# A change to a kernel

A Trainium2 kernel in Tile. Each change is traced through the code before it is run; then its result is given, and at the end why.

## The inputs

From the reference program:

~~~python
D_MODEL = 1024
BATCH = 1
SEQ = 1024
DEPTH = 2
BLOCK_Q = 128
EPS = 1e-6
MLA_HEADS = 6
MLA_Q_LORA = 384
MLA_KV_LORA = 256
MLA_NOPE = 64
MLA_ROPE = 32
MLA_V = 64
ROPE_THETA = 10000.0
DSA_HEADS = 5
DSA_DIM = 64
IDX_HEADS = 8
IDX_DIM = 64
DSA_TOPK = 256
SB_HEADS = 5
SB_DIM = 64
REL_BUCKETS = 32
REL_MAX_DIST = 128
D_FF = -(-8 * D_MODEL // (3 * 256)) * 256
PLE_DIM = 256
MIX_WIDTH = MLA_HEADS * MLA_V + DSA_HEADS * DSA_DIM + SB_HEADS * SB_DIM
IN_SPLITS = (MLA_Q_LORA, MLA_KV_LORA, MLA_ROPE,
             DSA_HEADS * DSA_DIM, DSA_DIM, DSA_DIM,
             IDX_HEADS * IDX_DIM, IDX_DIM, IDX_HEADS,
             SB_HEADS * SB_DIM, SB_HEADS * SB_DIM, SB_HEADS * SB_DIM)
D_IN = sum(IN_SPLITS)
kernel_name = "hybrid_mla_dsa_stickbreak_trunk"
_drawn_inputs = setup_inputs
def setup_inputs(seed: int = 0) -> dict:
    key = jax.random.key(seed)
    ks = jax.random.split(key, 18)
    f32 = jnp.float32
    nrm = lambda k, shape, scale: jax.random.normal(k, shape, f32) * scale
    gain = lambda k, shape: 1.0 + 0.05 * jax.random.normal(k, shape, f32)
    return {
        "x": nrm(ks[0], (BATCH, SEQ, D_MODEL), 1.0),
        "p": nrm(ks[1], (DEPTH, BATCH, SEQ, PLE_DIM), 1.0),
        "w_in": nrm(ks[2], (DEPTH, D_MODEL, D_IN), D_MODEL ** -0.5),
        "attn_norm": gain(ks[3], (DEPTH, D_MODEL)),
        "mla_q_norm": gain(ks[4], (DEPTH, MLA_Q_LORA)),
        "mla_w_uq": nrm(ks[5], (DEPTH, MLA_Q_LORA, MLA_HEADS * (MLA_NOPE + MLA_ROPE)), MLA_Q_LORA ** -0.5),
        "mla_kv_norm": gain(ks[6], (DEPTH, MLA_KV_LORA)),
        "mla_w_ukv": nrm(ks[7], (DEPTH, MLA_KV_LORA, MLA_HEADS * (MLA_NOPE + MLA_V)), MLA_KV_LORA ** -0.5),
        "rel_bias": nrm(ks[8], (REL_BUCKETS, DSA_HEADS), 0.5),
        "w_o": nrm(ks[9], (DEPTH, MIX_WIDTH, D_MODEL), MIX_WIDTH ** -0.5),
        "ffn_norm": gain(ks[10], (DEPTH, D_MODEL)),
        "w_gate": nrm(ks[11], (DEPTH, D_MODEL, D_FF), D_MODEL ** -0.5),
        "w_up": nrm(ks[12], (DEPTH, D_MODEL, D_FF), D_MODEL ** -0.5),
        "w_down": nrm(ks[13], (DEPTH, D_FF, D_MODEL), D_FF ** -0.5),
        "ple_norm": gain(ks[14], (DEPTH, D_MODEL)),
        "w_ple_gate": nrm(ks[15], (DEPTH, D_MODEL, D_MODEL), D_MODEL ** -0.5),
        "w_ple_proj": nrm(ks[16], (DEPTH, PLE_DIM, D_MODEL), PLE_DIM ** -0.5),
        "final_norm": gain(ks[17], (D_MODEL,)),
    }
def setup_inputs(seed=0):
    import zlib
    import numpy as np
    out = dict(_drawn_inputs(seed))
    spreads = {}
    factors = {'mla_q_norm': 8.0, 'mla_kv_norm': 6.962, 'ple_norm': 5.027}
    for name, (base, spread) in spreads.items():
        noise = np.random.default_rng([zlib.crc32(name.encode()), seed]).standard_normal(out[name].shape)
        drawn = base * np.exp(spread * noise) if base else spread * noise
        out[name] = __import__('jax').numpy.asarray(drawn.astype(out[name].dtype))
    for name, factor in factors.items():
        out[name] = (out[name] * factor).astype(out[name].dtype)
    return out
~~~

## The kernel

This version passes the check below. Parts that the changes do not touch are left out, as marked.

~~~python
import math
from contextlib import ExitStack
import concourse.bass as bass
import concourse.tile as tile
from concourse import mybir
from concourse._compat import with_exitstack
F32 = mybir.dt.float32
R = mybir.dt.float32r
BF = mybir.dt.bfloat16
I32 = mybir.dt.int32
AF = mybir.ActivationFunctionType
ALU = mybir.AluOpType
AX = mybir.AxisListType
T = 1024
D = 1024
DT = D // 128
NT = T // 128
DEPTH = 2
HALF = 512
F = 2816
FT = F // 128
FG = 4
PLE = 256
TOPK = 256
EPS = 1e-6
NEG = -1e30
BUCKETS = 32
MLA_H, DSA_H, SB_H, IDX_H = 6, 5, 5, 8
O_CQ, O_CKV, O_KR, O_DQ, O_DK, O_DV, O_IQ, O_IK, O_IW, O_SQ, O_SK, O_SV = (
    0, 384, 640, 672, 992, 1056, 1120, 1632, 1696, 1704, 2024, 2344)
D_IN = 2664
MIX_ORDER = (6, 7, 0, 1, 2, 3, 4, 5)
TC_ARGS = {}
MANUAL = {mybir.EngineType.PE}
BUBBLE = 14
LAG = (3, 3)
DENSE = {"in": 1272, "full": 2729, "last": 2123}
ATT = (256, 500)
TOPK_W = (51, 157)
def f32(ap):
    return ap.bitcast(F32)
def weave(main, side, main_total, side_total):
    credit, left, side_left = 0.0, float(main_total), float(side_total)
    live = True
    for w in main:
        if live:
            credit += w * side_left / max(left, 1.0)
            while credit > 0:
                v = next(side, -1)
                if v is None:
                    credit = 0.0
                elif v < 0:
                    live, credit = False, 0.0
                else:
                    credit -= v
                    side_left = max(side_left - v, 0.0)
        left -= w
    if live:
        for v in side:
            assert v is not None
@with_exitstack
def trunk(ctx: ExitStack, tc, x, p, w_in, attn_norm, mla_q_norm, mla_w_uq, mla_kv_norm, mla_w_ukv,
# ... lines 63 to 65 left out
    PE, ACT, DVE, POOL = nc.tensor, nc.scalar, nc.vector, nc.gpsimd
    def pool(name, bufs=1, **kw):
        return ctx.enter_context(tc.tile_pool(name=name, bufs=bufs, **kw))
    const = pool("const")
    wp = pool("wp", 2)
    dp = pool("dp", 2)
    ap = pool("ap", 1)
    sm = pool("sm", 4)
    PS = bass.MemoryType.PSUM
    psS, psT, psO, psD = pool("psS", 2, space=PS), pool("psT", 1, space=PS), pool("psO", 1, space=PS), pool("psD", 2, space=PS)
    dram = pool("dram", 1, space=bass.MemoryType.DRAM)
    def scratch(name, *shape):
        return dram.tile(list(shape), F32, name=name)
    def S_tile():
        return psS.tile([128, 2, HALF], F32, name="S")
    def T_tile():
        return psT.tile([128, HALF], F32, name="T")
    def D_tile():
        return psD.tile([128, HALF], F32, name="D")
    def act_tile(dt=R):
        return dp.tile([128, HALF], dt, name="act", bufs=25)
    def h_tile():
        return dp.tile([128, HALF], F32, name="h", bufs=8)
    def tmp_tile(dt=F32):
        return dp.tile([128, HALF], dt, name="tmp", bufs=4)
    def stage_tile():
        return dp.tile([128, HALF], F32, name="stg", bufs=3)
    def rr_tile():
        return dp.tile([128, HALF], F32, name="rr", bufs=2)
    done = {}
    def counted(g, name):
        done[name] = 0.0
        for w in g:
            done[name] += w or 0
            yield w
    identF = const.tile([128, 128], F32, name="identF")
# ... lines 102 to 104 left out
    identB = const.tile([128, 128], BF, name="identB")
    DVE.tensor_copy(identB, identF)
    flipF = const.tile([128, 128], F32, name="flipF")
# ... lines 108 to 110 left out
    flipR = const.tile([128, 128], R, name="flipR")
    DVE.tensor_copy(flipR, flipF)
    maskF = const.tile([128, 128], F32, name="maskF")
# ... lines 114 to 116 left out
    maskC = const.tile([128, 128], BF, name="maskC")
    DVE.tensor_copy(maskC, maskF)
    maskS = const.tile([128, 128], BF, name="maskS")
# ... lines 120 to 122 left out
    ones = const.tile([128, 1], F32, name="ones")
    DVE.memset(ones, 1.0)
    zeros = const.tile([128, 128], F32, name="zeros")
    DVE.memset(zeros, 0.0)
    s_q = const.tile([128, 1], F32, name="s_q")
    DVE.memset(s_q, 0.125)
    s_qk = const.tile([128, 1], F32, name="s_qk")
    DVE.memset(s_qk, 1.0)
    DVE.memset(s_qk[:64], 0.125)
    swp = const.tile([104, 128], F32, name="swp")
    def load_x(half):
        xt = []
        for t in range(4):
            r = slice((half * 4 + t) * 128, (half * 4 + t + 1) * 128)
            pair = []
            for c in range(2):
                a = act_tile(F32)
                nc.sync.dma_start(a, x[0, r, c * HALF:(c + 1) * HALF])
                pair.append(a)
            xt.append(pair)
        return xt
    xt = load_x(0)
    gains = {}
    GR = 3 * DEPTH * DT + DT + DEPTH * 5
    gall = const.tile([128, GR], F32, name="gall")
    gtmp = tmp_tile()
    r = 0
    for nm, src, k in (("attn", attn_norm, DT), ("ffn", ffn_norm, DT), ("ple", ple_norm, DT),
                       ("q", mla_q_norm, 3), ("kv", mla_kv_norm, 2)):
# ... lines 152 to 161 left out
    def split_w(raw, shape):
        hi = wp.tile(shape, R, name="wh")
        lo = wp.tile(shape, R, name="wl")
        ACT.copy(hi, raw)
        POOL.tensor_tensor(lo, raw, f32(hi), op=ALU.subtract)
        return hi, lo
    def load_cols(segs, kt):
        w = sum(s.shape[1] for s in segs)
        raw = wp.tile([128, kt, w], F32, name="wr", bufs=3)
        c = 0
        for s in segs:
            nc.sync.dma_start(raw[:, :, c:c + s.shape[1]], s.rearrange("(k p) m -> p k m", p=128))
            c += s.shape[1]
        return split_w(raw, [128, kt, w])
    later = []
    def gemm(ps, w, act, kt, m0=0, m=128, first=True, last=True):
        wh, wl = w
        for k in range(kt):
            ah, al = act[k]
            a, b = wh[:, k, m0:m0 + m], wl[:, k, m0:m0 + m]
            PE.matmul(ps, a, ah, start=first and k == 0, stop=False)
            PE.matmul(ps, a, al, start=False, stop=False)
            PE.matmul(ps, b, ah, start=False, stop=last and k == kt - 1)
            yield 3
            if k == 3:
                flush()
    def flush():
        while later:
            later.pop(0)()
    def split(src, hi, lo):
        ACT.copy(hi, src)
        DVE.tensor_sub(lo, src, f32(hi))
    def rstd_of(acc, width, scale=1.0):
# ... lines 195 to 197 left out
        ms = sm.tile([128, 4], F32, name="ms")
        DVE.tensor_scalar(ms, ps[:, :4], 1.0 / width, EPS, op0=ALU.mult, op1=ALU.add)
        y = sm.tile([128, 4], F32, name="rstd")
        a = sm.tile([128, 4], F32, name="rtmp")
        DVE.tensor_scalar(a.bitcast(I32), ms.bitcast(I32), 1, None, op0=ALU.logical_shift_right)
# ... lines 203 to 210 left out
    def replicate(r):
        ps = D_tile()
        for t in range(4):
            PE.transpose(ps[:, t * 128:(t + 1) * 128], r[:, t:t + 1].to_broadcast([128, 128]), identF)
        return ps
    class Norm:
        def __init__(self, n):
            self.n, self.acc, self.src = n, rr_tile(), []
        def tile(self, src):
            if not self.src:
                ACT.activation(self.acc, src, AF.Square)
            else:
                sq = tmp_tile()
                ACT.activation(sq, src, AF.Square)
                POOL.tensor_tensor(self.acc, self.acc, sq, op=ALU.add)
            self.src.append(src)
        def rstd(self, scale=1.0):
            return rstd_of(self.acc, 128 * self.n, scale)
        def split(self, gain, res):
            flush()
            yield BUBBLE
            r = self.rstd()
            yield BUBBLE
            ps = replicate(r)
            rr = rr_tile()
            ACT.copy(rr, ps)
            for d, s in enumerate(self.src):
                y = tmp_tile()
                DVE.scalar_tensor_tensor(y, s, gain[:, d:d + 1], rr, op0=ALU.mult, op1=ALU.mult)
                hi, lo = act_tile(), act_tile()
                split(y, hi, lo)
                res.append((hi, lo))
            yield BUBBLE
    h_d = {i: scratch(f"h{i}", DT, 128, HALF) for i in range(2)}
    sc = {}
    for L in range(DEPTH):
        for i in range(2):
# ... lines 248 to 258 left out
            sc["iw", k] = const.tile([128, 4, 8], F32, name=f"iw{L}{i}")
    tb_d = scratch("tb", DSA_H, 384)
    stored = set()
    def store(dst, src, *key):
        nc.sync.dma_start(dst, src)
        stored.add(key)
    def values(X, dst, *key):
        ps = D_tile()
        for t in range(4):
            PE.transpose(ps[:, t * 128:(t + 1) * 128], X[:, t * 128:(t + 1) * 128], identF)
        v = stage_tile()
        ACT.copy(v.rearrange("p (h t c) -> p t h c", h=2, t=4), ps.rearrange("p (t h c) -> p t h c", h=2, t=4))
        store(dst, v.rearrange("p (h t c) -> p h t c", h=2, t=4), *key)
    def in_projection(L, half, norm):
# ... lines 273 to 275 left out
        for d in range(DT):
            nc.sync.dma_start(h_d[half][d], norm.src[d])
        def proj(X, cols, scale=None, to=None, m=128):
            w = load_cols([w_in[L, :, a:b] for a, b in cols], DT)
            ps = D_tile()
            yield from gemm(ps[:m], w, hn, DT, m=m)
            if scale is None:
                ACT.copy(X[:m], ps[:m])
            else:
                ACT.activation(X[:m], ps[:m], AF.Copy, scale=scale)
            if to is not None:
                kind, j = to
                store(sc[kind, k][j], X, kind, k, j)
        yield from proj(stage_tile(), [(O_DQ + 256, O_DQ + 320), (O_IK, O_IK + 64)], s_qk, ("dq", 2))
        X = tmp_tile()
# ... lines 291 to 310 left out
            yield from proj(stage_tile(), [(O_IQ + 128 * j, O_IQ + 128 * j + 128)], s_q, ("iq", j))
        vcols = [(O_DV, O_DV + 64)] + [(O_SV + 64 * j, O_SV + 64 * j + 64) for j in range(SB_H)]
        for j in range(SB_H):
            if j % 2 == 0:
                X = stage_tile()
# ... lines 316 to 320 left out
        for j in range(2):
            X = h_tile()
            yield from proj(X, [(O_CKV + 128 * j, O_CKV + 128 * j + 128)])
            nkv.tile(X)
        for j in range(3):
            X = h_tile()
            yield from proj(X, [(O_CQ + 128 * j, O_CQ + 128 * j + 128)])
            nq.tile(X)
# ... lines 329 to 342 left out
        for j in range(3):
            for c0, kind in ((0, "mk"), (64, "mv")):
# ... lines 345 to 349 left out
                X = stage_tile()
# ... lines 351 to 357 left out
        for hh in range(MLA_H):
# ... lines 359 to 364 left out
            X = stage_tile()
            DVE.tensor_mul(X, ps, csr)
            store(sc["mq", k][hh], X, "mq", k, hh)
    def layer_rest(L, half):
# ... lines 369 to 379 left out
        for m in range(DT):
# ... lines 381 to 388 left out
            norm.tile(hm)
# ... lines 390 to 393 left out
        for g0 in range(0, FT, FG):
            fs = range(g0, min(g0 + FG, FT))
            act = []
            for f in fs:
# ... lines 398 to 408 left out
                split(t, hi, lo)
                act.append((hi, lo))
            if fs[-1] == FT - 1:
                pr = wp.tile([128, 4, PLE], F32, name="wr", bufs=3)
                nc.sync.dma_start(pr, p[L, 0, half * HALF:(half + 1) * HALF].rearrange("(t p) c -> p t c", p=128))
                for j in range(2):
                    ps = D_tile()
                    for t in range(4):
                        PE.transpose(ps[:, t * 128:(t + 1) * 128], pr[:, t, j * 128:(j + 1) * 128], identF)
                    hi, lo = act_tile(), act_tile()
                    split(ps, hi, lo)
                    pT.append((hi, lo))
            else:
                yield BUBBLE / 2
            for m in range(DT):
                if m % 2 == 0:
                    wd = load_cols([w_down[L, g0 * 128:(fs[-1] + 1) * 128, m * 128:(m + 2) * 128]], len(fs))
                ps = D_tile()
                yield from gemm(ps, wd, act, len(fs), m0=(m % 2) * 128)
                DVE.tensor_add(h[m], h[m], ps)
                if fs[-1] == FT - 1:
                    norm.tile(h[m])
        hn, pp = [], []
        for _ in norm.split(gains["ple", L], hn):
            while len(pp) < (3, 6, DT)[min(len(pp) // 3, 2)]:
                m = len(pp)
                if m % 4 == 0:
                    wj = load_cols([w_ple_proj[L, :, m * 128:(m + 4) * 128]], 2)
                ps = D_tile()
                yield from gemm(ps, wj, pT, 2, m0=(m % 4) * 128)
                e = act_tile(F32)
                ACT.copy(e, ps)
                pp.append(e)
        norm = Norm(DT)
        last = L == DEPTH - 1
        for m in range(DT):
# ... lines 445 to 451 left out
            norm.tile(h[m])
            if last:
                ACT.activation(h[m], h[m], AF.Copy, scale=gains["final"][:, m:m + 1])
        if not last:
            yield from in_projection(L + 1, half, norm)
            return
        yield BUBBLE
        r = norm.rstd()
        for t in range(4):
            for c in range(2):
                ps = D_tile()
                for d in range(4):
                    PE.transpose(ps[:, d * 128:(d + 1) * 128], h[c * 4 + d][:, t * 128:(t + 1) * 128], identF)
                o = act_tile(F32)
                if c:
                    ACT.activation(o, ps, AF.Copy, scale=r[:, t:t + 1])
                else:
                    DVE.tensor_scalar(o, ps, r[:, t:t + 1], None, op0=ALU.mult)
                tt = half * 4 + t
                nc.sync.dma_start(out[0, tt * 128:(tt + 1) * 128, c * HALF:(c + 1) * HALF], o)
                yield 2
    def attention(L, half):
        k = (L, half)
        nk = HALF * (half + 1)
        tiles = [4 * half + i for i in range(4)]
        itiles = [t for t in tiles if t >= 2]
# ... lines 478 to 480 left out
            o += 128 * (t + 1)
        isc = ap.tile([128, 3328], F32, name="isc")
        def have(*keys):
            return all(key in stored for key in keys)
        def halves(kind, *j):
            return [(kind, (L, i), *j) for i in range(half + 1)]
        def load_k(srcs):
            raw = ap.tile([128, T], F32, name="kraw")
            for i in range(half + 1):
                for r0, s in srcs((L, i)):
                    nc.sync.dma_start(raw[r0:r0 + s.shape[0], i * HALF:(i + 1) * HALF], s)
            kh, kl = ap.tile([128, T], R, name="kh"), ap.tile([128, T], R, name="kl")
            ACT.copy(kh[:, :nk], raw[:, :nk])
            DVE.tensor_sub(kl[:, :nk], raw[:, :nk], f32(kh[:, :nk]))
            return kh, kl
        def load_q(src):
            raw = ap.tile([128, HALF], F32, name="qraw")
            nc.sync.dma_start(raw[:64], src)
            nc.sync.dma_start(raw[64:], src)
            qs = ap.tile([128, HALF], R, name="qh", bufs=2)
            ACT.copy(qs, raw)
            DVE.tensor_sub(qs[64:], raw[64:], f32(qs[64:]))
            return qs
        def load_v(kind, j, i2):
            raw = ap.tile([128, NT, 64], F32, name="vraw")
            n = 4 * (half + 1)
            for i in range(half + 1):
                nc.sync.dma_start(raw[:, 4 * i:4 * i + 4, :], sc[kind, (L, i)][j][:, i2])
            V = ap.tile([128, NT, 128], R, name="V", bufs=2)
            ACT.copy(V[:, :n, :64], raw[:, :n])
            DVE.tensor_sub(V[:, :n, 64:], raw[:, :n], f32(V[:, :n, :64]))
            return V
        def scores(t, qs, ks, extra=None):
            n = 128 * (t + 1)
            w = max(n, 256)
            np_, w = (1, w) if w <= 512 else (2, w // 2)
            ql = (t % 4) * 128
            S = S_tile()
            for i in range(np_):
                mms = [(S[:, i, :w], a[:, ql:ql + 128], b[:, i * w:i * w + w]) for a, b in zip(qs, ks)]
                if i == np_ - 1 and extra is not None:
                    mms[1:1] = extra(t, S[:, i], n - i * w)
                for j, (o, a, b) in enumerate(mms):
                    PE.matmul(o, a, b, start=j == 0, stop=j == len(mms) - 1)
            if np_ == 1:
                return S[:, 0, :n], lambda a: a[:, :n], AX.X
            return S[:, :, :w], lambda a: a[:, :n].rearrange("p (a w) -> p a w", a=2), AX.XY
        def masked(mask):
            return lambda t, S, e: [(S[:, e - 128:e], identB, mask)]
        def P_tiles(name, bufs):
            if half:
                while True:
                    yield ap.tile([128, T], F32, name=name, bufs=bufs)
            a = ap.tile([128, 2, HALF], F32, name=name, bufs=bufs)
            yield a[:, 0]
            yield a[:, 1]
        class Chunk:
            def __init__(self, head, c, mix, row):
                self.head, self.c, self.mix, self.row = head, c, mix, row
                self.n = c + 1
                self.P, self.S, self.pt = [], [None, None], {}
            def scores(self, q):
                self.S[q] = scores(2 * self.c + q, *self.head.qk())
            def piece(self, jp):
                ps = self.ps = T_tile()
                for jj in range(2):
                    for q in range(2):
                        j, t = 2 * jp + jj, 2 * self.c + q
                        o = ps[:, jj * 256 + q * 128:jj * 256 + q * 128 + 128]
                        src = zeros if j > t else self.P[q][:, j * 128:(j + 1) * 128]
                        PE.transpose(o, src, identF)
            def post_piece(self, jp):
                pt = self.pt[jp] = ap.tile([128, 2, HALF], R, name="PT", bufs=2)
                ACT.copy(pt[:, 0], self.ps)
                DVE.tensor_sub(pt[:, 1], self.ps, f32(pt[:, 0]))
            def pv(self, jp):
                if jp == 0:
                    self.O = psO.tile([128, HALF], F32, name="O")
                pt = self.pt.pop(jp)
                for jj in range(2):
                    j = 2 * jp + jj
                    for s in range(2):
                        PE.matmul(self.O[:, :256], self.head.V[:, j, :], pt[:, s, jj * 256:(jj + 1) * 256],
                                  start=j == 0 and s == 0, stop=j == 2 * self.n - 1 and s == 1)
            def out(self):
                return self.mix()[self.row:self.row + 64, (self.c % 2) * 256:(self.c % 2) * 256 + 256]
            def folded(self, dst):
                o = sm.tile([64, 256], F32, name="o", bufs=2)
                ACT.copy(o, self.O[64:128, :256])
                DVE.tensor_add(dst if dst is not None else o, self.O[:64, :256], o)
                return o
        class Softmax(Chunk):
            def post_scores(self, q):
                t = 2 * self.c + q
                S, view, axis = self.S[q]
                if q == 0:
                    self.rs = sm.tile([128, 2], F32, name="rs")
                    self.tiles = P_tiles("P", 4)
                P = next(self.tiles)
                nm = sm.tile([128, 2], F32, name="nm")
                am = self.head.addmask
                if am is None or t < 2:
                    DVE.tensor_reduce(nm[:, 0:1], S, axis=axis, op=ALU.max, negate=True)
                    src = S
                else:
                    DVE.tensor_tensor_reduce(view(P), S, view(am(t)), 1.0, NEG, op0=ALU.add,
                                             op1=ALU.max, accum_out=nm[:, 1:2])
                    DVE.tensor_scalar(nm[:, 0:1], nm[:, 1:2], -1.0, None, op0=ALU.mult)
                    src = view(P)
                ACT.activation(view(P), src, AF.Exp, bias=nm[:, 0:1], accum_out=self.rs[:, q:q + 1])
                if q == 1:
                    DVE.reciprocal(self.rs, self.rs)
                self.P.append(P)
            def norm(self):
                for q in range(2):
                    PE.transpose(self.O[:64, 256 + q * 128:384 + q * 128],
                                 self.rs[:, q:q + 1].to_broadcast([128, 64]), identF)
            def finish(self):
                o = self.folded(None)
                DVE.tensor_mul(self.out(), o, self.O[:64, 256:])
        class Stick(Chunk):
            def post_scores(self, q):
                S, view, _ = self.S[q]
                n = 128 * (2 * self.c + q + 1)
                if q == 0:
                    self.tiles, self.atiles = P_tiles("P", 4), P_tiles("A", 2)
                P, A = next(self.tiles), next(self.atiles)
                ACT.activation(view(A), S, AF.Sigmoid, scale=-1.0)
                ACT.activation(view(P), S, AF.Sigmoid)
                DVE.tensor_tensor_scan(A[:, :n][:, ::-1], A[:, :n][:, ::-1],
                                       zeros[:, 0:1].to_broadcast([128, n]),
                                       initial=1.0, op0=ALU.mult, op1=ALU.add)
                POOL.tensor_tensor(P[:, :n - 1], P[:, :n - 1], A[:, 1:n], op=ALU.mult)
                self.P.append(P)
            def norm(self):
                pass
            def finish(self):
                self.folded(self.out())
        mixes = {}
        def mix_of(i):
            def f():
                j = i // 2
                if j not in mixes:
                    mixes[j] = ap.tile([128, HALF], F32, name="mix", bufs=3)
                return mixes[j]
            return f, (i % 2) * 64
        class Head:
            addmask = None
            def __init__(self, kind, i, done):
                self.kind, self.i, self.done = kind, i, done
                mix, row = mix_of(i)
                self.chunks = [kind.chunk(self, c, mix, row) for c in (2 * half, 2 * half + 1)]
            def store(self):
                if self.done:
                    store(sc["mix", k][self.i // 2], mixes[self.i // 2], "mix", k, self.i // 2)
        class StickHead(Head):
            chunk = Stick
            def needs(self):
                j = self.i - MLA_H - DSA_H
                return halves("sb", j) + halves("v", (j + 1) // 2)
            def load(self):
                j = self.i - MLA_H - DSA_H
                self.q = load_q(sc["sb", k][j][:64])
                self.k = load_k(lambda kk: [(0, sc["sb", kk][j][64:]), (64, sc["sb", kk][j][64:])])
                self.V = load_v("v", (j + 1) // 2, (j + 1) % 2)
            def qk(self):
                return (self.q, self.q), self.k, masked(maskS)
        class LatentHead(Head):
            chunk = Softmax
            def needs(self):
                i = self.i
                return [("mq", k, i)] + halves("mk", i // 2) + halves("kr") + halves("mv", i // 2)
            def load(self):
                i, r = self.i, (self.i % 2) * 64
                raw = ap.tile([128, HALF], F32, name="qraw")
                nc.sync.dma_start(raw, sc["mq", k][i])
                qh = ap.tile([128, HALF], R, name="qh", bufs=2)
                ql = ap.tile([128, HALF], R, name="ql")
                split(raw, qh, ql)
                kh, kl = load_k(lambda kk: [(0, sc["mk", kk][i // 2][r:r + 64]), (64, sc["kr", kk]),
                                            (96, sc["kr", kk])])
                self.q, self.k = (qh, qh, ql), (kh, kl, kh)
                self.V = load_v("mv", i // 2, i % 2)
            def qk(self):
                return self.q, self.k, masked(maskC)
        class SparseHead(Head):
            chunk = Softmax
            shared = {}
            def addmask(self, t):
                return isc[:, off[t]:off[t] + 128 * (t + 1)]
            def needs(self):
                return [("dq", k, j) for j in range(3)] + halves("dk") + halves("v", 0)
            def load(self):
                j = self.i - MLA_H
                r = (j % 2) * 64
                if j == 0:
                    sh = SparseHead.shared
                    sh["k"] = load_k(lambda kk: [(0, sc["dk", kk]), (64, sc["dk", kk])])
                    sh["V"] = load_v("v", 0, 0)
                self.k, self.V = SparseHead.shared["k"], SparseHead.shared["V"]
                self.q = load_q(sc["dq", k][j // 2][r:r + 64])
                traw = ap.tile([128, 256], F32, name="traw")
                src = tb_d[j]
                nc.sync.dma_start(traw, bass.AP(tensor=src.tensor, offset=src.offset, ap=[[1, 128], [1, 256]]))
                self.tb = ap.tile([128, 2, 256], R, name="tb", bufs=2)
                split(traw, self.tb[:, 0], self.tb[:, 1])
            def bias(self, t, S, e):
                if t == 0:
                    return [(S[:, :128], flipR, self.tb[:, s, 128:]) for s in range(2)]
                return [(S[:, e - 256:e], flipR, self.tb[:, s, :]) for s in range(2)]
            def qk(self):
                return (self.q, self.q), self.k, self.bias
        def indexer():
            while not have(*halves("dq", 2)):
                yield None
            kh, kl = load_k(lambda kk: [(0, sc["dq", kk][2][64:]), (64, sc["dq", kk][2][64:])])
            post = []
            def accumulate(hh, t, S, view):
                n = 128 * (t + 1)
                rl = ap.tile([128, T], F32, name="P", bufs=4)
                ACT.activation(view(rl), S, AF.Relu)
                acc = isc[:, off[t]:off[t] + n]
                w = sc["iw", k][:, t % 4, hh:hh + 1]
                if hh == 0:
                    DVE.tensor_scalar(acc, rl[:, :n], w, None, op0=ALU.mult)
                else:
                    DVE.scalar_tensor_tensor(acc, rl[:, :n], w, acc, op0=ALU.mult, op1=ALU.add)
                if hh == IDX_H - 1:
                    DVE.tensor_add(acc[:, n - 128:], acc[:, n - 128:], maskF)
            def load(hh):
                r0 = (hh % 2) * 64
                return load_q(sc["iq", k][hh // 2][r0:r0 + 64])
            while not have(("iq", k, 0), ("iw", k)):
                yield None
            nxt = load(0)
            for hh in range(IDX_H):
                qs = nxt
                while hh + 1 < IDX_H and not have(("iq", k, (hh + 1) // 2)):
                    yield None
                for i, t in enumerate(itiles):
                    while len(post) > 1:
                        post.pop(0)()
                    S, view, _ = scores(t, (qs, qs), (kh, kl))
                    post.append(lambda hh=hh, t=t, S=S, view=view: accumulate(hh, t, S, view))
                    if i == 0 and hh + 1 < IDX_H:
                        nxt = load(hh + 1)
                    yield 0.5 + (t + 1) * 0.5
            while post:
                post.pop(0)()
        def topk():
            ni = len(itiles)
            def small(name, dt):
                return sm.tile([128, 4], dt, name=name, bufs=1)[:, :ni]
            cnt, key, xm, cand, inc = small("cnt", F32), small("key", I32), small("xm", I32), small("cand", I32), small("inc", I32)
            junk = ap.tile([128, T], mybir.dt.uint8, name="junk")
            def count(c, op):
                for i, t in enumerate(itiles):
                    n = 128 * (t + 1)
                    DVE.tensor_scalar(junk[:, :n], isc[:, off[t]:off[t] + n], c[:, i:i + 1], None,
                                      op0=op, op1=ALU.add, accum_out=cnt[:, i:i + 1])
                    yield 0.13 + n / 960
            DVE.memset(cand, 0)
            yield from count(cand.bitcast(F32), ALU.is_ge)
            DVE.tensor_scalar(inc, cnt, float(TOPK), None, op0=ALU.is_ge)
            DVE.tensor_scalar(inc, inc, -1.0, None, op0=ALU.mult)
            DVE.tensor_scalar(xm, inc, -1, None, op0=ALU.bitwise_xor)
            DVE.memset(key, 0)
            for b in range(30, -1, -1):
                DVE.scalar_tensor_tensor(cand, key, 1 << b, xm, op0=ALU.bitwise_or, op1=ALU.bitwise_xor)
                yield from count(cand.bitcast(F32), ALU.is_ge)
                DVE.tensor_scalar(inc, cnt, float(TOPK), float(1 << b), op0=ALU.is_ge, op1=ALU.mult)
                DVE.tensor_tensor(key, key, inc, op=ALU.bitwise_or)
                yield 0.2
            DVE.tensor_tensor(cand, key, xm, op=ALU.bitwise_xor)
            thr = cand.bitcast(F32)
            yield from count(thr, ALU.is_gt)
            DVE.tensor_scalar(cnt, cnt, -1.0, float(TOPK), op0=ALU.mult, op1=ALU.add)
            for i, t in enumerate(itiles):
                n = 128 * (t + 1)
                s = isc[:, off[t]:off[t] + n]
                c = slice(i, i + 1)
                eq, cum = (ap.tile([128, T], F32, name="A", bufs=2) for _ in range(2))
                DVE.tensor_scalar(eq[:, :n], s, thr[:, c], None, op0=ALU.is_equal)
                DVE.tensor_tensor_scan(cum[:, :n], ones.to_broadcast([128, n]), eq[:, :n], initial=0.0,
                                       op0=ALU.mult, op1=ALU.add)
                yield 2.5 * n / 960
                DVE.scalar_tensor_tensor(eq[:, :n], cum[:, :n], cnt[:, c], eq[:, :n], op0=ALU.is_le, op1=ALU.mult)
                DVE.scalar_tensor_tensor(eq[:, :n], s, thr[:, c], eq[:, :n], op0=ALU.is_gt, op1=ALU.add)
                DVE.tensor_scalar(s, eq[:, :n], -NEG, NEG, op0=ALU.mult, op1=ALU.add)
                yield 2.5 * n / 960
        yield from indexer()
        heads = [StickHead(StickHead, MLA_H + DSA_H + j, j % 2 == 0 and j > 0) for j in range(SB_H)]
        heads += [LatentHead(LatentHead, j, j % 2 == 1) for j in range(MLA_H)]
        heads += [SparseHead(SparseHead, MLA_H + j, j % 2 == 1 or j == DSA_H - 1) for j in range(DSA_H)]
        post, prod = {}, {}
        def at(d, step, f, *a):
            d.setdefault(step, []).append((f, a))
        loads, first_sparse = {}, None
        s0 = 4
        for hd in heads:
            for ci, ch in enumerate(hd.chunks):
                lag = LAG[half]
                if ci == 0:
                    loads.setdefault(max(s0 - lag - 2, 0), []).append(hd)
                    if hd.kind is SparseHead and first_sparse is None:
                        first_sparse = s0 - lag + 1
                for q in range(2):
                    at(prod, s0 - lag + q, ch.scores, q)
                    at(post, s0 - lag + q + 1, ch.post_scores, q)
                for jp in range(ch.n):
                    at(prod, s0 + jp, ch.piece, jp)
                    at(post, s0 + jp + 1, ch.post_piece, jp)
                    at(prod, s0 + jp + 1, ch.pv, jp)
                at(prod, s0 + ch.n, ch.norm)
                at(post, s0 + ch.n + 1, ch.finish)
                if ci == 1:
                    at(post, s0 + ch.n + 1, hd.store)
                s0 += ch.n
        order = {"finish": 0, "store": 1, "post_piece": 2, "post_scores": 3, "pv": 4, "norm": 5, "piece": 6, "scores": 7}
        background = counted(topk(), f"topk{half}")
        tk = TOPK_W[half] / max(first_sparse - 1, 1)
        credit = 0.0
        for step in range(s0 + 3):
            if step == first_sparse:
                for _ in background:
                    pass
            for f, a in sorted(post.get(step, []), key=lambda fa: order[fa[0].__name__]):
                f(*a)
            credit += tk
            while credit > 0:
                credit -= next(background, 1e9)
            for hd in loads.get(step, []):
                while not have(*hd.needs()):
                    yield None
                hd.load()
            for f, a in sorted(prod.get(step, []), key=lambda fa: order[fa[0].__name__]):
                f(*a)
                yield 1.0
            yield 0.5
    def to_features(xt, half):
        h = []
        norm = Norm(DT)
        for d in range(DT):
            ps = D_tile()
            for t in range(4):
                PE.transpose(ps[:, t * 128:(t + 1) * 128], xt[t][d // 4][:, (d % 4) * 128:(d % 4 + 1) * 128], identF)
            hd = h_tile()
            if d % 2:
                ACT.copy(hd, ps)
            else:
                DVE.tensor_copy(hd, ps)
            h.append(hd)
            norm.tile(hd)
        return norm
    nc.sync.dma_start(swp, swap[:104])
    ctx.enter_context(tc.manual_schedule(engines=MANUAL))
    norm = to_features(xt, 0)
    bk = act_tile(F32)
    nc.sync.dma_start(bk[:33, :384], buckets)
    rb = const.tile([33, DSA_H], F32, name="rb")
    DVE.memset(rb[32:33], NEG)
    nc.sync.dma_start(rb[:32], rel_bias)
    ps = D_tile()
    PE.matmul(ps[:DSA_H, :384], rb, bk[:33, :384], start=True, stop=True)
    bv = tmp_tile()
    DVE.tensor_copy(bv[:DSA_H, :384], ps[:DSA_H, :384])
    nc.sync.dma_start(tb_d, bv[:DSA_H, :384])
    def first():
        yield from in_projection(0, 0, norm)
        second = to_features(load_x(1), 1)
        yield from in_projection(0, 1, second)
    parts = ((first, (), 0, 0, "in"), (layer_rest, (0, 0), 0, 1, "full"), (layer_rest, (0, 1), 1, 0, "full"),
             (layer_rest, (1, 0), 1, 1, "last"))
    for f, a, L, half, name in parts:
# ... lines 855 to 858 left out
_INS = ['x', 'p', 'w_in', 'attn_norm', 'mla_q_norm', 'mla_w_uq', 'mla_kv_norm', 'mla_w_ukv', 'rel_bias', 'w_o',
        'ffn_norm', 'w_gate', 'w_up', 'w_down', 'ple_norm', 'w_ple_gate', 'w_ple_proj', 'final_norm']
_OUTS = [((1, T, D), 'float32')]
def _constants():
    import numpy as np
    half = 16
    inv = np.float32(10000.0) ** (-np.arange(half, dtype=np.float32) / np.float32(half))
    ang = (np.arange(T, dtype=np.float32)[None, :] * inv[:, None]).astype(np.float32)
    cos, sin = np.cos(ang), np.sin(ang)
    rope = np.ones((128, T), np.float32)
    rope[64:80], rope[80:96], rope[96:112], rope[112:128] = cos, cos, -sin, sin
    b = np.zeros((BUCKETS + 1, 384), np.float32)
    for i in range(383):
        d = 255 - i
        if d < 0:
            b[BUCKETS, i] = 1.0
            continue
        k = d if d < BUCKETS // 2 else min(BUCKETS - 1, BUCKETS // 2 + int(
            math.log(d / (BUCKETS // 2)) / math.log(128 / (BUCKETS // 2)) * (BUCKETS - BUCKETS // 2)))
        b[k, i] += 1.0
# ... lines 879 to 883 left out
def kernel(**inputs):
    import numpy as _np
    import concourse.bacc as _bacc
    import concourse.tile as _tile
    from concourse import mybir as _mybir
    from concourse.bass_utils import run_bass_kernel_spmd as _run
    nc = _bacc.Bacc("TRN2", target_bir_lowering=False, num_devices=1)
    arrays, args = {}, []
    given = {n: inputs[n] for n in _INS} | _constants()
    for name, a in given.items():
        a = _np.ascontiguousarray(a)
        arrays[f"in_{name}_dram"] = a
        args.append(nc.dram_tensor(f"in_{name}_dram", a.shape, _mybir.dt.from_np(a.dtype), kind="ExternalInput").ap())
    for i, (shape, dtype) in enumerate(_OUTS):
        dt = _mybir.dt.from_np(_np.dtype(dtype))
        args.append(nc.dram_tensor(f"out_{i}_dram", shape, dt, kind="ExternalOutput").ap())
# ... lines 900 to 905 left out
~~~

## The check

Each version is built for the chip and then run in the instruction-level simulator with its race detector on. The run must end, and the outputs must be finite and agree with the reference within bounds. A version can fail by a data race, a semaphore race, a deadlock, NaN or inf, wrong values, a read of memory that it has not written, or a refusal by the build. The simulator fills memory that was never written with NaN and refuses most reads of bytes that still belong to an earlier tile. Tile gives a tile its slot at its first write; tiles of one tag take their slots in the order in which the code first writes them, while other ready work may be reordered; a deadlock over slots is found when the kernel is built.

## Change 1, to the kernel above

~~~diff
--- before.py
+++ after.py
@@ -30,8 +30,9 @@
     0, 384, 640, 672, 992, 1056, 1120, 1632, 1696, 1704, 2024, 2344)
 D_IN = 2664
 MIX_ORDER = (6, 7, 0, 1, 2, 3, 4, 5)
-TC_ARGS = {}
-MANUAL = {mybir.EngineType.PE}
+TC_ARGS = {"schedule_with_timeline_sim": True}
+MANUAL = {mybir.EngineType.PE, mybir.EngineType.DVE}
+TOPK_RATE = (0.8, 1.3)
 BUBBLE = 14
 LAG = (3, 3)
 DENSE = {"in": 1272, "full": 2729, "last": 2123}
@@ -484,32 +485,36 @@
             return all(key in stored for key in keys)
         def halves(kind, *j):
             return [(kind, (L, i), *j) for i in range(half + 1)]
-        def load_k(srcs):
+        def fetch_k(srcs):
             raw = ap.tile([128, T], F32, name="kraw")
             for i in range(half + 1):
                 for r0, s in srcs((L, i)):
                     nc.sync.dma_start(raw[r0:r0 + s.shape[0], i * HALF:(i + 1) * HALF], s)
-            kh, kl = ap.tile([128, T], R, name="kh"), ap.tile([128, T], R, name="kl")
-            ACT.copy(kh[:, :nk], raw[:, :nk])
-            DVE.tensor_sub(kl[:, :nk], raw[:, :nk], f32(kh[:, :nk]))
-            return kh, kl
-        def load_q(src):
+            def f():
+                kh, kl = ap.tile([128, T], R, name="kh"), ap.tile([128, T], R, name="kl")
+                split(raw[:, :nk], kh[:, :nk], kl[:, :nk])
+                return kh, kl
+            return f
+        def fetch_q(src):
             raw = ap.tile([128, HALF], F32, name="qraw")
             nc.sync.dma_start(raw[:64], src)
             nc.sync.dma_start(raw[64:], src)
-            qs = ap.tile([128, HALF], R, name="qh", bufs=2)
-            ACT.copy(qs, raw)
-            DVE.tensor_sub(qs[64:], raw[64:], f32(qs[64:]))
-            return qs
-        def load_v(kind, j, i2):
+            def f():
+                qs = ap.tile([128, HALF], R, name="qh", bufs=2)
+                ACT.copy(qs, raw)
+                DVE.tensor_sub(qs[64:], raw[64:], f32(qs[64:]))
+                return qs
+            return f
+        def fetch_v(kind, j, i2):
             raw = ap.tile([128, NT, 64], F32, name="vraw")
             n = 4 * (half + 1)
             for i in range(half + 1):
                 nc.sync.dma_start(raw[:, 4 * i:4 * i + 4, :], sc[kind, (L, i)][j][:, i2])
-            V = ap.tile([128, NT, 128], R, name="V", bufs=2)
-            ACT.copy(V[:, :n, :64], raw[:, :n])
-            DVE.tensor_sub(V[:, :n, 64:], raw[:, :n], f32(V[:, :n, :64]))
-            return V
+            def f():
+                V = ap.tile([128, NT, 128], R, name="V", bufs=2)
+                split(raw[:, :n], V[:, :n, :64], V[:, :n, 64:])
+                return V
+            return f
         def scores(t, qs, ks, extra=None):
             n = 128 * (t + 1)
             w = max(n, 256)
@@ -625,11 +630,17 @@
                 return mixes[j]
             return f, (i % 2) * 64
         class Head:
-            addmask = None
+            addmask = v = None
             def __init__(self, kind, i, done):
                 self.kind, self.i, self.done = kind, i, done
                 mix, row = mix_of(i)
                 self.chunks = [kind.chunk(self, c, mix, row) for c in (2 * half, 2 * half + 1)]
+            def fetch_values(self):
+                if self.v is not None:
+                    self.fv = fetch_v(*self.v)
+            def split_values(self):
+                if self.v is not None:
+                    self.V = self.fv()
             def store(self):
                 if self.done:
                     store(sc["mix", k][self.i // 2], mixes[self.i // 2], "mix", k, self.i // 2)
@@ -638,11 +649,13 @@
             def needs(self):
                 j = self.i - MLA_H - DSA_H
                 return halves("sb", j) + halves("v", (j + 1) // 2)
-            def load(self):
+            def fetch(self):
                 j = self.i - MLA_H - DSA_H
-                self.q = load_q(sc["sb", k][j][:64])
-                self.k = load_k(lambda kk: [(0, sc["sb", kk][j][64:]), (64, sc["sb", kk][j][64:])])
-                self.V = load_v("v", (j + 1) // 2, (j + 1) % 2)
+                self.v = "v", (j + 1) // 2, (j + 1) % 2
+                self.f = (fetch_q(sc["sb", k][j][:64]),
+                          fetch_k(lambda kk: [(0, sc["sb", kk][j][64:]), (64, sc["sb", kk][j][64:])]))
+            def split(self):
+                self.q, self.k = (f() for f in self.f)
             def qk(self):
                 return (self.q, self.q), self.k, masked(maskS)
         class LatentHead(Head):
@@ -650,40 +663,43 @@
             def needs(self):
                 i = self.i
                 return [("mq", k, i)] + halves("mk", i // 2) + halves("kr") + halves("mv", i // 2)
-            def load(self):
+            def fetch(self):
                 i, r = self.i, (self.i % 2) * 64
-                raw = ap.tile([128, HALF], F32, name="qraw")
-                nc.sync.dma_start(raw, sc["mq", k][i])
+                self.raw = ap.tile([128, HALF], F32, name="qraw")
+                nc.sync.dma_start(self.raw, sc["mq", k][i])
+                self.v = "mv", i // 2, i % 2
+                self.f = fetch_k(lambda kk: [(0, sc["mk", kk][i // 2][r:r + 64]), (64, sc["kr", kk]),
+                                             (96, sc["kr", kk])])
+            def split(self):
                 qh = ap.tile([128, HALF], R, name="qh", bufs=2)
                 ql = ap.tile([128, HALF], R, name="ql")
-                split(raw, qh, ql)
-                kh, kl = load_k(lambda kk: [(0, sc["mk", kk][i // 2][r:r + 64]), (64, sc["kr", kk]),
-                                            (96, sc["kr", kk])])
+                split(self.raw, qh, ql)
+                kh, kl = self.f()
                 self.q, self.k = (qh, qh, ql), (kh, kl, kh)
-                self.V = load_v("mv", i // 2, i % 2)
             def qk(self):
                 return self.q, self.k, masked(maskC)
         class SparseHead(Head):
             chunk = Softmax
-            shared = {}
             def addmask(self, t):
                 return isc[:, off[t]:off[t] + 128 * (t + 1)]
             def needs(self):
                 return [("dq", k, j) for j in range(3)] + halves("dk") + halves("v", 0)
-            def load(self):
+            def fetch(self):
                 j = self.i - MLA_H
                 r = (j % 2) * 64
                 if j == 0:
-                    sh = SparseHead.shared
-                    sh["k"] = load_k(lambda kk: [(0, sc["dk", kk]), (64, sc["dk", kk])])
-                    sh["V"] = load_v("v", 0, 0)
-                self.k, self.V = SparseHead.shared["k"], SparseHead.shared["V"]
-                self.q = load_q(sc["dq", k][j // 2][r:r + 64])
-                traw = ap.tile([128, 256], F32, name="traw")
+                    SparseHead.f = fetch_k(lambda kk: [(0, sc["dk", kk]), (64, sc["dk", kk])])
+                self.fq = fetch_q(sc["dq", k][j // 2][r:r + 64])
+                self.traw = ap.tile([128, 256], F32, name="traw")
                 src = tb_d[j]
-                nc.sync.dma_start(traw, bass.AP(tensor=src.tensor, offset=src.offset, ap=[[1, 128], [1, 256]]))
+                nc.sync.dma_start(self.traw, bass.AP(tensor=src.tensor, offset=src.offset, ap=[[1, 128], [1, 256]]))
+            def split(self):
+                if self.i == MLA_H:
+                    SparseHead.V = fetch_v("v", 0, 0)()
+                    SparseHead.k = SparseHead.f()
+                self.q = self.fq()
                 self.tb = ap.tile([128, 2, 256], R, name="tb", bufs=2)
-                split(traw, self.tb[:, 0], self.tb[:, 1])
+                split(self.traw, self.tb[:, 0], self.tb[:, 1])
             def bias(self, t, S, e):
                 if t == 0:
                     return [(S[:, :128], flipR, self.tb[:, s, 128:]) for s in range(2)]
@@ -693,8 +709,7 @@
         def indexer():
             while not have(*halves("dq", 2)):
                 yield None
-            kh, kl = load_k(lambda kk: [(0, sc["dq", kk][2][64:]), (64, sc["dq", kk][2][64:])])
-            post = []
+            kh, kl = fetch_k(lambda kk: [(0, sc["dq", kk][2][64:]), (64, sc["dq", kk][2][64:])])()
             def accumulate(hh, t, S, view):
                 n = 128 * (t + 1)
                 rl = ap.tile([128, T], F32, name="P", bufs=4)
@@ -709,24 +724,20 @@
                     DVE.tensor_add(acc[:, n - 128:], acc[:, n - 128:], maskF)
             def load(hh):
                 r0 = (hh % 2) * 64
-                return load_q(sc["iq", k][hh // 2][r0:r0 + 64])
+                return fetch_q(sc["iq", k][hh // 2][r0:r0 + 64])
             while not have(("iq", k, 0), ("iw", k)):
                 yield None
             nxt = load(0)
             for hh in range(IDX_H):
-                qs = nxt
+                qs = nxt()
                 while hh + 1 < IDX_H and not have(("iq", k, (hh + 1) // 2)):
                     yield None
                 for i, t in enumerate(itiles):
-                    while len(post) > 1:
-                        post.pop(0)()
                     S, view, _ = scores(t, (qs, qs), (kh, kl))
-                    post.append(lambda hh=hh, t=t, S=S, view=view: accumulate(hh, t, S, view))
+                    accumulate(hh, t, S, view)
                     if i == 0 and hh + 1 < IDX_H:
                         nxt = load(hh + 1)
                     yield 0.5 + (t + 1) * 0.5
-            while post:
-                post.pop(0)()
         def topk():
             ni = len(itiles)
             def small(name, dt):
@@ -775,13 +786,16 @@
         post, prod = {}, {}
         def at(d, step, f, *a):
             d.setdefault(step, []).append((f, a))
-        loads, first_sparse = {}, None
-        s0 = 4
+        load, first_sparse, nb = {}, None, 3 + 4 * half
+        s0 = LAG[half] + 2
         for hd in heads:
             for ci, ch in enumerate(hd.chunks):
                 lag = LAG[half]
                 if ci == 0:
-                    loads.setdefault(max(s0 - lag - 2, 0), []).append(hd)
+                    at(load, s0 - lag - 2, hd.fetch)
+                    at(load, s0 - lag - 1, hd.split)
+                    at(load, s0 - 3, hd.fetch_values)
+                    at(load, s0 - 1, hd.split_values)
                     if hd.kind is SparseHead and first_sparse is None:
                         first_sparse = s0 - lag + 1
                 for q in range(2):
@@ -801,22 +815,23 @@
         tk = TOPK_W[half] / max(first_sparse - 1, 1)
         credit = 0.0
         for step in range(s0 + 3):
-            if step == first_sparse:
+            w = 0.5
+            for f, a in sorted(prod.get(step, []), key=lambda fa: order[fa[0].__name__]):
+                f(*a)
+                w += 1.0
+            for f, a in load.get(step, []):
+                while f.__name__ == "fetch" and not have(*f.__self__.needs()):
+                    yield None
+                f(*a)
+            if step + 1 == first_sparse:
                 for _ in background:
                     pass
-            for f, a in sorted(post.get(step, []), key=lambda fa: order[fa[0].__name__]):
+            for f, a in sorted(post.get(step + 1, []), key=lambda fa: order[fa[0].__name__]):
                 f(*a)
-            credit += tk
+            credit += tk * (TOPK_RATE[0] if step < SB_H * nb else TOPK_RATE[1])
             while credit > 0:
                 credit -= next(background, 1e9)
-            for hd in loads.get(step, []):
-                while not have(*hd.needs()):
-                    yield None
-                hd.load()
-            for f, a in sorted(prod.get(step, []), key=lambda fa: order[fa[0].__name__]):
-                f(*a)
-                yield 1.0
-            yield 0.5
+            yield w
     def to_features(xt, half):
         h = []
         norm = Norm(DT)
~~~

### Trace

1. The diff, hunk by hunk.
 - `TC_ARGS` gains a timeline option. `MANUAL` gains DVE beside PE. `TOPK_RATE` is new.
 - `load_k/load_q/load_v` become `fetch_*`. The DMA into `kraw`, `qraw`, `vraw` (one slot each) is issued at once. A closure later writes `kh`, `kl` (one slot each), `qh` (2) and `V` (2).
 - `Head` gains `fetch_values` and `split_values`.
 - `StickHead`, `LatentHead` and `SparseHead` split `load` into `fetch` and `split`. The sparse head fetches and splits its shared `V` inside `split`.
 - `indexer` calls `accumulate` straight after `scores`, without the two-deep `post` list.
 - Load steps become s0-lag-2 (fetch), s0-lag-1 (split), s0-3 (fetch values) and s0-1 (split values). The first s0 becomes `LAG[half] + 2` = 5.
 - The step loop now emits `prod[step]`, then `load[step]`, then `post[step + 1]`, then the top-k share, and yields once.

2. Does any name break? Inside a method called `split`, the call `split(self.raw, qh, ql)` resolves to the enclosing function, because class scope is not searched from a method body. `SparseHead.f`, `.V` and `.k` are set by the head with `self.i == MLA_H`, and later sparse heads read `.V` and `.k` as class attributes. `self.v` stays None there, so `split_values` leaves `V` alone. The names hold.

3. What does the `MANUAL` change imply? With DVE listed, `tc.manual_schedule(engines=MANUAL)` is taken to keep DVE in emission order, as PE already was. ACT and POOL remain free. A slot reuse that is out of step with emission order can therefore close a cycle through DVE. Each tag needs a check that the old tile's last reader is emitted before a DVE instruction that needs the new tile.

4. `qraw` and `kraw`: can the indexer's pending fetch interleave with a head's? `yield from indexer()` stands in `attention` itself, ahead of the heads, and not inside `topk`. Within it, `qs = nxt()` splits head hh before `nxt = load(hh + 1)` fetches the next. Heads fetch at s0-5 and split at s0-4, and the next head fetches three steps later at the earliest. One slot suffices.

5. `kh` and `kl` have one slot. In half 0, n = 1 and 2, so a head takes 3 steps. The old head's last scores are chunk 1, q=1, at s0+1-3+1 = s0-1. The new head's split is at (s0+3)-4 = s0-1. `prod` is emitted before `load` in that step, so the old reads come first. In half 1, n = 3 and 4: last scores at s0+1, next split at s0+3. That tag is safe.

6. PSUM tags under the new order. `T` has one slot: `piece` in `prod[s]`, its `post_piece` in the same call after it, the next `piece` in the next call. `O`: a chunk's `finish` is in `post[s0+n+1]`, emitted in call s0+n, and the next chunk's first `pv` is in `prod[s0+n+1]`. `S` has two slots and at most two scores fall in a step (s0-2 in half 0), with posts before the next call. All follow emission order.

7. `V`, two slots, ordinary heads in half 0. `V` of head h is first written at s0-1. Head h-2 has its chunk 1 at s0(h-2)+1, with `pv` for jp=0,1; its last is at s0(h-2)+3 = s0-3. That is before s0-1, so two slots are enough there.

8. `V` at the first sparse head in half 0, with numbers. Eleven heads precede it at 3 steps each: head 9 has s0=32, head 10 has s0=35, head 11 (sparse) has s0=38.
 - Load step 34 holds head 10's `split_values` (35-1) and head 11's `split` (38-3-1). Head 10 was appended first.
 - `vraw` is no trouble: head 10's values were fetched at 32 and are split before the sparse `fetch_v("v", 0, 0)()` fetches.
 - V10 takes the slot of V8, whose last `pv` was at 29+3 = 32.
 - V11 then needs the slot of V9.

9. When is V9 last read? Head 9's chunk 1 has s0=33 and `self.n` = 2. `at(prod, s0 + jp + 1, ch.pv, jp)` puts jp=0 at 34 and jp=1 at 35. So `prod[35]` still reads V9, one call after V11 is split in call 34. Three V tiles overlap in emission order with two slots.

10. Could DVE simply wait this out? `split(raw[:, :n], V[:, :n, :64], V[:, :n, 64:])` issues `ACT.copy(hi, src)`, V11's first write, which waits for V9 to be released. `DVE.tensor_sub(lo, src, f32(hi))` waits for that copy. After the load in the same call 34 comes `post[35]`, containing `post_piece(1)` of head 9 chunk 1 (33+1+1 = 35). It emits `DVE.tensor_sub(pt[:, 1], self.ps, f32(pt[:, 0]))`, behind V11's subtraction in DVE order. `pv(1)` in `prod[35]` reads `pt[:, s, ...]` with s=0 and 1, so it needs that subtraction.

11. The cycle is therefore: V11 ACT copy waits for V9's release; V9's release waits for PE `pv(1)`; that waits for DVE's `pt[:, 1]`; that stands behind DVE's V11 subtraction; that waits for the V11 ACT copy. ACT's freedom does not cut it, since the copy lacks a slot rather than a turn. A DVE free to reorder would run the `pt` subtraction first; the new `MANUAL` takes that away.

12. Does half 1 share it? Head 9's last `pv` is at s0(9)+3+3+1 = s0(10). The sparse split is at s0(10)+7-4 = s0(10)+3, later. Half 1 is clear, but attention for layer 0, half 0 meets step 34 anyway.

13. Other places. The `act` tag before the ple gate holds `pT` 4 + six `pp` + `hn` 16 = 26 tiles over 25 slots. The last `lo` waits for the `pT` gemms of m=6,7. Only about one attention step fits among those yields, and its PE work depends on earlier DVE work, so this is a tight spot but no shown failure. The left-out lines of `layer_rest`, `in_projection` and `rstd_of` are not judged.

14. Weighing: operands are unchanged in kind, and no unordered access was found. The V cycle depends only on step arithmetic and DVE emission order, so it would be met whatever the timing, while slots are being assigned. The forecast is a deadlock over the `V` slots found when the kernel is built.

Verdict before the run: it deadlocks (chance of passing: 6 in 100).

### Result

The version deadlocked.

~~~text
DeadlockException: Deadlock detected!
Tile traw_3715 (needed by I-3716, InstDMACopy from kernel.py::695) is waiting for a slot of tag 'traw' (without tag= or offset=, a tile's tag is its name) of pool 'ap' (bufs=1); all of that tag's slots are held by traw_3519.
Tile qraw_3712 (needed by I-3713, InstDMACopy from kernel.py::500) is waiting for a slot of tag 'qraw' (without tag= or offset=, a tile's tag is its name) of pool 'ap' (bufs=1); all of that tag's slots are held by qraw_3516.
Tile kraw_4918 (needed by I-4919, InstDMACopy from kernel.py::492) is waiting for a slot of tag 'kraw' (without tag= or offset=, a tile's tag is its name) of pool 'ap' (bufs=1); all of that tag's slots are held by kraw_3513.
Tile vraw_6237 (needed by I-6238, InstDMACopy from kernel.py::512) is waiting for a slot of tag 'vraw' (without tag= or offset=, a tile's tag is its name) of pool 'ap' (bufs=1); all of that tag's slots are held by vraw_3585.
Tile V_3587 (needed by I-3588, InstTensorCopy from kernel.py::193) is waiting for a slot of tag 'V' (without tag= or offset=, a tile's tag is its name) of pool 'ap' (bufs=2); all of that tag's slots are held by V_3385, V_3582.
Tile wh_3754 (needed by I-3756, InstTensorCopy from kernel.py::166) is waiting for a slot of tag 'wh' (without tag= or offset=, a tile's tag is its name) of pool 'wp' (bufs=2); all of that tag's slots are held by wh_3613, wh_3676.
Tile wr_3998 (needed by I-3999, InstDMACopy from kernel.py::174) is waiting for a slot of tag 'wr' (without tag= or offset=, a tile's tag is its name) of pool 'wp' (bufs=3); all of that tag's slots are held by wr_3751, wr_3854, wr_3933.
If the tiles on a line above must be live at the same time, raise bufs= for their tag or give some of them another tag.
  line 915, in kernel: with _tile.TileContext(nc) as tc:
~~~

## Trying a fix

Steps 8 to 11 found it: V_3587 is the first sparse head's tile, waiting while V_3385 (head 9) and V_3582 (head 10) hold both slots. The shared values must be split at s0-1, as for other heads; that needs no third slot and no extra SBUF.

~~~diff
--- before.py
+++ after.py
@@ -689,4 +689,5 @@
                 r = (j % 2) * 64
                 if j == 0:
+                    self.v = "v", 0, 0
                     SparseHead.f = fetch_k(lambda kk: [(0, sc["dk", kk]), (64, sc["dk", kk])])
                 self.fq = fetch_q(sc["dq", k][j // 2][r:r + 64])
@@ -696,9 +697,11 @@
             def split(self):
                 if self.i == MLA_H:
-                    SparseHead.V = fetch_v("v", 0, 0)()
                     SparseHead.k = SparseHead.f()
                 self.q = self.fq()
                 self.tb = ap.tile([128, 2, 256], R, name="tb", bufs=2)
                 split(self.traw, self.tb[:, 0], self.tb[:, 1])
+            def split_values(self):
+                if self.v is not None:
+                    SparseHead.V = self.fv()
             def bias(self, t, S, e):
                 if t == 0:
~~~

In half 0 the shared V is now fetched in call 35 and split in call 37, after head 9's last `pv` in `prod[35]` and before its own first `pv` in `prod[39]`. Two slots then suffice, and later sparse heads read the class attribute. The remaining risk is the tight `act` count of 26 over 25 before the ple gate, and DVE order in the left-out lines; neither shows a cycle, so a pass is likelier than not. Chance of passing: 77 in 100.

The patched version passed the check.

The run confirms that the `V` deadlock is gone and that no other fault was met; the patched version was not run on a chip. The patch cures the fault. It gives up three calls of lead for the shared `V`, split in call 37 instead of 34. The forecast's "must be split at s0-1" is stricter than the cycle asks: in half 0 a split in the load part of any call from 35 to 38 comes after `prod[35]` and before `prod[39]`. The forecast's "26 over 25" is false: all eight `pp` precede `hn`, when `pT` has no later reader, so 24 tiles remain.

## Why change 1 failed

The deciding rule comes from the message together with the code: where an engine keeps emission order, none of its instructions may be, or depend on, a tile's first write that waits for a reader which itself needs a later instruction of that engine.

The original kernel also wrote `V` ahead of an older reader, but DVE was not in `MANUAL` and could run the `pt` subtraction first.

On a chip. The build stops while the instructions are being ordered, so no program exists and nothing reaches a chip.

The trace in hindsight. The trace's forecast was right. Steps 8 to 11 decided it, and their numbers recount.

Step 13 is false in "six `pp`" and "The last `lo` waits for the `pT` gemms of m=6,7". The bound `(3, 6, DT)[min(len(pp) // 3, 2)]` is re-evaluated on each pass: at 3 it becomes 6, at 6 it becomes 8. All eight `pp` are made at the first yield, before any `hn` tile, so `pT` has no later reader, and 8 + 16 = 24 fit in 25.

Step 3 guessed from a name that `MANUAL` keeps DVE in emission order. The deadlock, and the pass of the patched version, agree with that, though the message does not name DVE.

To carry over. When an engine is pinned to emission order and tile writes are moved between steps, list for each tag the call of every first write and of the last read of the tile whose slot it takes. Check especially where one kind of head gives way to another and their schedules differ.
